# A change to a kernel

A Trainium2 kernel in raw Bass. Each change is traced through the code before it is run; then its result is given, and at the end why.

## The inputs

From the reference program:

~~~python
D_MODEL = 1024
BATCH = 1
SEQ = 256
DEPTH = 1
DEC_BATCH = 1
DEC_SEQ = 1024
PAST_LEN = 512
GRID_W = 64
D_MIX = D_MODEL
D_FOURIER = D_MIX // 2
N_FOURIER_GROUPS = 4
FOURIER_GROUP_W = D_FOURIER // N_FOURIER_GROUPS
D_RET = D_MIX - D_FOURIER
N_RET_HEADS = 4
HEAD_DIM = D_RET // N_RET_HEADS
CHUNK = 128
N_EXPERTS = 16
EC_CAPACITY_FACTOR = 2
D_EXPERT_FF = 2816
ROPE_BASE = 10000.0
EPS = 1e-6
D_IN_PROJ = D_FOURIER + 5 * D_RET
LOG_GAMMA_FWD = np.log(1.0 - 2.0 ** (-5.0 - np.arange(N_RET_HEADS))).astype(np.float32)
LOG_GAMMA_BWD = np.log(1.0 - 2.0 ** (-5.5 - np.arange(N_RET_HEADS))).astype(np.float32)
kernel_name = "hybrid_fnet_retention_ec_moe_diffusion_step"
_drawn_inputs = setup_inputs
def setup_inputs(seed: int = 0) -> dict:
    key = jax.random.key(seed)
    ks = jax.random.split(key, 20)
    f32 = jnp.float32
    nrm = lambda k, shape, s: jax.random.normal(k, shape, f32) * s
    return {
        "x_prompt": nrm(ks[0], (BATCH, SEQ, D_MODEL), 1.0),
        "x_sample": nrm(ks[1], (DEC_BATCH, DEC_SEQ, D_MODEL), 1.0),
        "state_ret": nrm(ks[2], (DEC_BATCH, DEPTH, 2, N_RET_HEADS, HEAD_DIM, HEAD_DIM), 0.5),
        "c": nrm(ks[3], (DEC_BATCH, D_MODEL), 1.0),
        "c_ctx": nrm(ks[4], (D_MODEL,), 1.0),
        "norm1_g": 1.0 + nrm(ks[5], (DEPTH, D_MODEL), 0.01),
        "norm2_g": 1.0 + nrm(ks[6], (DEPTH, D_MODEL), 0.01),
        "final_g": 1.0 + nrm(ks[7], (D_MODEL,), 0.01),
        "w_mod": nrm(ks[8], (DEPTH, D_MODEL, 6 * D_MODEL), D_MODEL ** -0.5),
        "b_mod": nrm(ks[9], (DEPTH, 6 * D_MODEL), 0.01),
        "w_in": nrm(ks[10], (DEPTH, D_MODEL, D_IN_PROJ), D_MODEL ** -0.5),
        "w_fmix": nrm(ks[11], (DEPTH, N_FOURIER_GROUPS, FOURIER_GROUP_W, FOURIER_GROUP_W), FOURIER_GROUP_W ** -0.5),
        "w_out": nrm(ks[12], (DEPTH, D_MIX, D_MODEL), D_MIX ** -0.5),
        "w_router": nrm(ks[13], (DEPTH, D_MODEL, N_EXPERTS), D_MODEL ** -0.5),
        "w_gate": nrm(ks[14], (DEPTH, N_EXPERTS, D_MODEL, D_EXPERT_FF), D_MODEL ** -0.5),
        "w_up": nrm(ks[15], (DEPTH, N_EXPERTS, D_MODEL, D_EXPERT_FF), D_MODEL ** -0.5),
        "w_down": nrm(ks[16], (DEPTH, N_EXPERTS, D_EXPERT_FF, D_MODEL), D_EXPERT_FF ** -0.5),
    }
def setup_inputs(seed=0):
    import zlib
    import numpy as np
    out = dict(_drawn_inputs(seed))
    spreads = {}
    factors = {'norm1_g': 4.282, 'norm2_g': 4.21, 'final_g': 5.737}
    for name, (base, spread) in spreads.items():
        noise = np.random.default_rng([zlib.crc32(name.encode()), seed]).standard_normal(out[name].shape)
        drawn = base * np.exp(spread * noise) if base else spread * noise
        out[name] = __import__('jax').numpy.asarray(drawn.astype(out[name].dtype))
    for name, factor in factors.items():
        out[name] = (out[name] * factor).astype(out[name].dtype)
    return out
~~~

## The kernel

This version passes the check below. Parts that the changes do not touch are left out, as marked.

~~~python
import numpy as np
import concourse.bass as bass
from concourse import mybir
from contextlib import ExitStack
F32 = mybir.dt.float32
F32R = mybir.dt.float32r
I32 = mybir.dt.int32
U32 = mybir.dt.uint32
ALU = mybir.AluOpType
ACT = mybir.ActivationFunctionType
AX = mybir.AxisListType
P = 128
D = 1024
NK = D // P
N_S, N_P = 1024, 256
N = N_S + N_P
TS, TP = N_S // P, N_P // P
T = TS + TP
H = 4
DIN = 3072
E = 16
FF = 2816
CS, CP = 2 * N_S // E, 2 * N_P // E
C = CS + CP
W_STEP = 256
STEPS = FF // W_STEP
# ... lines 27 to 64 left out
def build(nc, io, stop_after="G"):
    ctx = ExitStack()
    with ctx:
        def sem(name):
            sems.append(nc.alloc_semaphore(name=name))
            return sems[-1]
        sems = []
        def sb(name, shape, dt=F32, c=ctx):
            return c.enter_context(nc.sbuf_tensor(name, shape, dt))
        def ps(name, shape, c, dt=F32):
            return c.enter_context(nc.psum_tensor(name, shape, dt))
        catT = io["catT"] if "catT" in io else nc.dram_tensor("catT", [D, N], F32).ap()
# ... lines 77 to 79 left out
        ident = sb("ident", [P, P])
        vecT = sb("vecT", [P, 80])
        modT = sb("modT", [P, 6, NK, 2])
        scaleA = sb("scaleA", [P, 2, NK, 2])
# ... lines 84 to 86 left out
        def waits(eng, *pairs):
            pairs = [(sm, v if isinstance(v, int) else eng.to_reg(v)) for sm, v in pairs]
            eng.wait_ge(a_const, 16)
            for sm, v in pairs:
                eng.wait_ge(sm, v)
# ... lines 92 to 95 left out
        with ExitStack() as c:
            WR = 2
# ... lines 98 to 208 left out
        with ExitStack() as c:
            NG = 4
# ... lines 211 to 214 left out
            AT = sb("AT", [P, T, 2, P], F32, c)
# ... lines 216 to 232 left out
            yT = sb("yT", [P, 2, P], F32, c)
# ... lines 234 to 262 left out
            with nc.Block() as block:
# ... lines 264 to 309 left out
                def _(pe):
# ... lines 311 to 313 left out
                    def project(t, use, w, cols):
                        for k in range(NK):
                            for a, b in ((0, 0), (0, 1), (1, 0)):
                                mm = pe.matmul(proj[use % 2][:, 0:cols], hT[a][:, k, t * P:(t + 1) * P], w[b][:, k, :],
                                               start=(k == 0 and a == b), stop=(k == NK - 1 and a == 1))
                        mm.then_inc(b_proj, 1)
                    def body(h, last):
# ... lines 321 to 349 left out
                        for g in range(T + 3):
                            if g < T:
# ... lines 352 to 367 left out
                                for d in range(2):
                                    alone = (t, d) in ((TS, 0), (T - 1, 1))
                                    mm = pe.matmul(ops[g % 2][:, d * P:(d + 1) * P], AT[:, t, d, :],
                                                   p[:, t, 2 * P:3 * P], start=True, stop=alone)
                                    if not alone:
                                        mm = pe.matmul(ops[g % 2][:, d * P:(d + 1) * P], qTd[:, t, d, :],
# ... lines 374 to 382 left out
                def _(act):
                    for sm, n in ((b_hi, NG), (b_gate, 2), (b_trc, 1), (b_yc, 1)):
                        act.sem_inc(sm, n)
                    def split_hi(h, k, gates):
                        act.wait_ge(b_raw[k % NG], 16 * (4 * h + (2 if gates else 0) + k // NG + 1))
                        dst, cols = (wg[0], 256) if gates else (wq[0], 384)
# ... lines 389 to 392 left out
                    def body(h, last):
                        for s in range(T + 1):
                            if s < T:
# ... lines 396 to 398 left out
                                for d in range(2):
                                    op = act.activation(vdec[:, s % 2, d, :], p[:, s, 2 * P:3 * P], ACT.Copy,
                                                        scale=kdec[:, bass.ds(h, 1), d])
# ... lines 402 to 545 left out
        with ExitStack() as c:
            NG = 4
# ... lines 548 to 556 left out
            UT = sb("UT", [P, N], F32, c)
            Ue = sb("Ue", [P, 513], F32, c)
            Uo = sb("Uo", [P, 512], F32, c)
            Z = sb("Z", [P, 6, 2, P], F32, c)
# ... lines 561 to 574 left out
            with nc.Block() as block:
# ... lines 576 to 600 left out
                def _(pe):
                    def project(g):
                        pe.wait_ge(c_hi, NG + NK * g + NK)
                        pe.wait_ge(c_lo, NG + NK * g + NK)
                        for q, (a, b) in enumerate(token_groups):
                            pe.wait_ge(c_ut, 3 * g + q + 1)
                            for k in range(NK):
                                for i, j in ((0, 0), (0, 1), (1, 0)):
                                    mm = pe.matmul(up[q][:, 0:b - a], w[i][:, k, :], hT[j][:, k, a:b],
                                                   start=(k == 0 and i == j), stop=(k == NK - 1 and i == 1))
                            mm.then_inc(c_up, 1)
                    def mix(g):
                        m = M[:, bass.ds(g, 1), :, :].rearrange("p g a v -> p (g a) v")
                        pe.wait_ge(c_fold, g + 1)
                        for n in range(6):
                            pe.wait_ge((c_za, c_zd)[n % 2], 3 * g + n // 2 + 1)
                            if n < 4:
                                pe.matmul(zp[n % 2][:, 0:P], Ue[:, n * P:(n + 1) * P], m[:, 0, :], start=True, stop=True)
                                mm = pe.matmul(zp[n % 2][:, P:2 * P], Uo[:, n * P:(n + 1) * P], m[:, 1, :],
                                               start=True, stop=True)
                            else:
                                t = TS + n - 4
                                mm = pe.matmul(zp[n % 2][:, 0:2 * P], UT[:, t * P:(t + 1) * P], m, start=True, stop=True)
# ... lines 624 to 639 left out
                        for n in range(2):
                            for a in range(2):
                                mm = pe.matmul(pm[:, 0:N_P], Z[:, 4 + n, a, :], cdft[:, n, a, :],
# ... lines 643 to 645 left out
                    for g in range(H):
                        for a in range(2):
                            mm = pe.matmul(zp[g // 2][:, (g % 2 * 2 + a) * P:(g % 2 * 2 + a + 1) * P], chan[:, a, :],
# ... lines 649 to 660 left out
                def _(act):
# ... lines 662 to 679 left out
                    def finish(g):
                        act.wait_ge(c_pos, g + 1)
                        act.activation(Bs[:], pb[:], ACT.Copy).then_inc(c_bs, 1)
                        act.wait_ge(c_out, 16 * (g + 1))
                        act.activation(yf[:, 512:513], pm[:, 256:257], ACT.Copy)
                        act.activation(yf[:, N_S:N], pm[:, 0:N_P], ACT.Copy).then_inc(c_ya, 1)
                    split_hi(0)
                    for i in range(2):
                        act.wait_ge(c_m, 2 * i + 2)
                        act.activation(M[:, 2 * i:2 * i + 2, :, :].rearrange("p g a v -> p (g a v)"), zp[i][:],
                                       ACT.Copy).then_inc(c_mc, 1)
# ... lines 691 to 701 left out
                def _(dve):
                    for sm, n in ((c_lo, NG), (c_zd, 1), (c_yd, 1)):
                        dve.sem_inc(sm, n)
                    def split_lo(g):
                        for k in range(NK):
                            dve.wait_ge(c_hi, NG + NK * g + k + 1)
                            dve.tensor_tensor(w[1][:, k, :], raw[:, k % NG, :], w[0][:, k, :].bitcast(F32),
                                              ALU.subtract).then_inc(c_lo, 1)
# ... lines 710 to 718 left out
                    def finish(g):
                        dve.wait_ge(c_bs, g + 1)
                        dve.wait_ge(c_out, 16 * (g + 1))
                        dve.tensor_tensor(yf[:, 0:512], pa[:], Bs[:], ALU.add)
                        dve.tensor_tensor(yf[:, 1023:512:-1], pa[:, 1:512], Bs[:, 1:512], ALU.subtract).then_inc(c_yd, 1)
# ... lines 724 to 728 left out
                        tiles(g)
                        dve.wait_ge(c_row, g + 1)
                        fold(g + 1)
                        finish(g)
                    tiles(H - 1)
                    finish(H - 1)
        stack_h.close()
# ... lines 736 to 748 stand in the diff
            x1 = sb("x1", [P, 2, D], F32, c)
            xn = sb("xn", [P, 2, D], F32, c)
            h2T = sb("h2T", [P, 2, NK, P], F32, c)
            sq = sb("sqD", [P, D], F32, c)
            ss = sb("ss", [P, 2, 1], F32, c)
            rs = sb("rsD", [P, 2, 1], F32, c)
            wr = sb("wr", [P, NK, E], F32, c)
            ops = [ps(f"opsD{i}", [P, 1024], c) for i in range(2)]
            trs = ps("trs", [P, 1024], c)
            lg = ps("lg", [P, 512], c)
            d_raw = [sem(f"d_raw{i}") for i in range(NW)]
            d_wr, d_cat, d_x = sem("d_wr"), [sem("d_cat0"), sem("d_cat1")], [sem("d_res0"), sem("d_res1")]
            d_hi, d_lo, d_ones, d_diag, d_bc, d_bcc = (sem("d_hi"), sem("d_lo"), sem("d_ones"), sem("d_diag"),
                                                       sem("d_bc"), sem("d_bcc"))
# ... lines 763 to 780 left out
            with nc.Block() as block:
                @block.sync
                def _(sp):
                    for sm in d_st:
                        sp.sem_inc(sm, 32)
# ... lines 786 to 792 left out
                    def step(n, slot):
                        if inside(n, 0):
                            if not isinstance(n, int) or n >= 2:
                                sp.wait_ge(d_x1, n - 1)
                            if isinstance(n, int) and n >= TS:
                                src = io["x_prompt"][0, (n - TS) * P:(n - TS + 1) * P, :]
                            else:
                                src = io["x_sample"][0, bass.ds(n * P, P), :]
                            sp.dma_start(xt[:, slot, :], src).then_inc(d_x[slot], 16)
                        if inside(n, 2) and (not isinstance(n, int)):
# ... lines 803 to 807 left out
                        if inside(n, -1):
                            sp.wait_ge(d_xn, n)
                            for dst, src in ((acc, x1), (xn2, xn)):
                                sp.dma_start(dst[bass.ds((n - 1) * P, P), :], src[:, 1 - slot, :]).then_inc(d_st[1 - slot], 16)
                    schedule(sp, step)
                    for sm in d_st:
                        sp.wait_ge(sm, 32 + 32 * T // 2)
                @block.tensor
                def _(pe):
                    pe.sem_inc(d_mm, 2)
# ... lines 818 to 828 stand in the diff
                        if inside(n, 0):
                            pe.wait_ge(d_clo, 2 + n + 1)
                            pe.wait_ge(d_gx, n + 1)
                            for half in range(2):
                                for k in range(NK):
                                    for a, b in ((0, 0), (0, 1), (1, 0)):
                                        mm = pe.matmul(ops[slot][:, half * 512:(half + 1) * 512], ca[a][:, slot, k, :],
                                                       wo[b][:, k, half * 512:(half + 1) * 512],
                                                       start=(k == 0 and a == b), stop=(k == NK - 1 and a == 1))
                            mm.then_inc(d_mm, 1)
                        if inside(n, -2):
# ... lines 840 to 842 left out
                            for k in range(NK):
                                mm = pe.transpose(trs[:, k * P:(k + 1) * P], xn[:, slot, k * P:(k + 1) * P], ident[:])
                            mm.then_inc(d_tr, 1)
                            pe.wait_ge(d_h2, 1 + t + 1)
                            pe.wait_ge(d_lc, t + 1)
                            for k in range(NK):
                                mm = pe.matmul(lg[:, 0:E], h2T[:, slot, k, :], wr[:, k, :], start=(k == 0), stop=(k == NK - 1))
                            mm.then_inc(d_lg, 1)
                    schedule(pe, step)
                @block.scalar
                def _(act):
                    for sm, n in ((d_chi, 2), (d_h2, 1), (d_lc, 1)):
                        act.sem_inc(sm, n)
# ... lines 856 to 865 stand in the diff
                        act.activation(ca[0][:, slot, :, :], rawc[:, slot, :, :], ACT.Copy).then_inc(d_chi, 1)
                    split(0, 0)
                    def step(n, slot):
                        if inside(n, 1):
                            split(n + 1, 1 - slot)
                        if inside(n, -1):
                            act.wait_ge(d_x1, n)
                            act.activation(sq[:], x1[:, 1 - slot, :], ACT.Square,
                                           accum_out=ss[:, 1 - slot, :]).then_inc(d_sq, 1)
                        if inside(n, -2):
# ... lines 876 to 878 left out
                            for k in range(NK):
                                op = act.activation(h2T[:, slot, k, :], trs[:, k * P:(k + 1) * P], ACT.Identity,
                                                    bias=modT[:, 3, k, r:r + 1], scale=scaleA[:, 1, k, r:r + 1])
                            op.then_inc(d_h2, 1)
                            waits(act, (d_lg, 2 + t + 1))
                            act.activation(L[:, bass.ds(t, 1), :], lg[:, 0:E].unsqueeze(1), ACT.Copy).then_inc(d_lc, 1)
                    schedule(act, step)
                @block.vector
                def _(dve):
# ... lines 888 to 903 stand in the diff
                                          ALU.subtract).then_inc(d_clo, 1)
                    split(0, 0)
                    def step(n, slot):
                        if inside(n, 1):
                            split(n + 1, 1 - slot)
                        if inside(n, -1):
# ... lines 910 to 916 stand in the diff
                    schedule(dve, step)
                @block.gpsimd
                def _(gp):
                    def step(n, slot):
                        if inside(n, -1):
                            t, at = n - 1, 1 - slot
                            gp.wait_ge(d_x[at], 8 * (t - at) + 16)
                            gp.wait_ge(d_gx, 2 + t + 1)
                            gp.tensor_tensor(x1[:, at, :], x1[:, at, :], xt[:, at, :], ALU.add).then_inc(d_x1, 1)
                            waits(gp, (d_sq, t + 1))
                            gp.tensor_scalar(ss[:, at, :], ss[:, at, :], 1.0 / D, EPS, ALU.mult, ALU.add).then_inc(d_ms, 1)
                            gp.wait_ge(d_ms, t + 1)
                            gp.tensor_tensor(rs[:, at, :], ss[:, at, :], nhalf[:, 0:1], ALU.pow).then_inc(d_rs, 1)
# ... lines 930 to 932 left out
        with ExitStack() as c:
            mx = sb("mx", [P, T], F32, c)
            sm_ = sb("sm", [P, T], F32, c)
            affP = sb("affP", [P, TS, 48], F32, c)
            top = sb("top", [48, N_S], F32, c)
            vals = sb("topv", [48, P], F32, c)
            idxu = sb("topi", [48, P], U32, c)
            idxf = sb("idxf", [48, P], F32, c)
            tb = ps("tb", [48, 1024], c)
            ti, tv = ps("ti", [P, 512], c), ps("tv", [P, 512], c)
            e_v, e_exp, e_aff, e_tb, e_t, e_f, e_tt, e_dbg = (sem("e_v"), sem("e_exp"), sem("e_aff"), sem("e_tb"),
                                                            sem("e_t"), sem("e_f"), sem("e_tt"), sem("e_dbg"))
            ROUNDS = CS // 8
            with nc.Block() as block:
# ... lines 947 to 951 left out
                def _(pe):
                    pe.wait_ge(e_aff, 1)
                    for t in range(TS):
                        mm = pe.transpose(tb[:, t * P:(t + 1) * P], affP[:, t, :], ident[:])
                    mm.then_inc(e_tb, 1)
                    pe.wait_ge(e_f, 2)
                    pe.transpose(ti[:, 0:48], idxf[:], ident[0:48, 0:48])
                    pe.transpose(tv[:, 0:48], vals[:], ident[0:48, 0:48]).then_inc(e_tt, 1)
                @block.vector
                def _(dve):
                    count = [0]
                    def own(op):
                        count[0] += 1
                        op.then_inc(e_v, 1)
                        dve.wait_ge(e_v, count[0])
                    own(dve.tensor_reduce(mx[:], L[:], AX.X, ALU.max))
                    own(dve.tensor_tensor(L[:], L[:], mx[:].unsqueeze(2).broadcast_to([P, T, E]), ALU.subtract))
                    own(dve.memset(affP[:], -1.0))
                    dve.wait_ge(e_exp, 1)
                    own(dve.tensor_reduce(sm_[:], L[:], AX.X, ALU.add))
                    own(dve.reciprocal(sm_[:], sm_[:]))
                    rcp = sm_[:].unsqueeze(2).broadcast_to([P, T, E])
                    dve.tensor_tensor(affP[:, :, 0:E], L[:, 0:TS, :], rcp[:, 0:TS, :], ALU.mult)
                    dve.tensor_tensor(affP[:, 0:TP, 32:48], L[:, TS:T, :], rcp[:, TS:T, :], ALU.mult).then_inc(e_aff, 1)
                    dve.wait_ge(e_tb, 1)
                    own(dve.tensor_copy(top[:], tb[:]))
                    for n in range(ROUNDS):
                        v = vals[:, 8 * n:8 * n + 8]
                        own(dve.max(v, top[:]))
# ... lines 981 to 988 stand in the diff
                    dve.tensor_copy(gT[:], tv[:, 0:48]).then_inc(e_t, 1)
                if "vals" in io:
                    @block.sync
                    def _(sp):
                        sp.wait_ge(e_t, 1)
                        sp.dma_start(io["vals"], vals[:]).then_inc(e_dbg, 16)
                        sp.dma_start(io["idx"], idxf[:]).then_inc(e_dbg, 16)
# ... lines 996 to 999 left out
        with ExitStack() as c:
            RING = 3
            G_, U_, D_ = 0, 1, 2
            raw = sb("rawW", [P, RING, 3, NK * W_STEP], F32, c)
            wGU = [[sb(f"w{n}_{x}", [P, NK, W_STEP], F32R, c) for x in ("hi", "lo")] for n in "GU"]
            wD = [sb(f"wD_{x}", [P, 2, 2, D], F32R, c) for x in ("hi", "lo")]
            X = sb("X", [P, NK, 2 * C], F32R, c)
            xm = sb("xm", [P, NK, C], F32, c)
# ... lines 1008 to 1021 stand in the diff
            f_gl, f_ga, f_sg = sem("f_gl"), sem("f_ga"), sem("f_sg")
# ... lines 1023 to 1031 stand in the diff
            wu_ = io["w_up"][0].rearrange("e (k p) f -> p e k f", p=P)
            wd_ = io["w_down"][0].rearrange("e (s f p) d -> p e s f d", p=P, f=2)
            pair = lambda t, e: t[:].rearrange("p (a e) -> p a e", e=E)[:, 0:3:2, bass.ds(e, 1)]
            def experts(eng, body):
                body(0, True, False)
                with eng.Fori(1, E - 1) as e:
                    body(e, False, False)
                body(E - 1, False, True)
            def raw_ready(eng, kind, e, i):
                eng.wait_ge(f_raw[kind][i % RING], 16 * (USES[i % RING] * e + i // RING + 1))
            def split_part(kind, i, half, part):
                a, b = half * NK * W_STEP // 2, (half + 1) * NK * W_STEP // 2
                if kind == D_:
                    dst = wD[part][:, i % 2, half, :]
                else:
                    dst = wGU[kind][part][:, half * NK // 2:(half + 1) * NK // 2, :].rearrange("p k f -> p (k f)")
                return dst, raw[:, i % RING, kind, a:b]
            def lo_half(eng, kind, e, i, half):
                eng.wait_ge(f_hi[kind], 2 * (STEPS * e + i) + half + 1)
                (hi, src), (lo, _) = split_part(kind, i, half, 0), split_part(kind, i, half, 1)
                eng.tensor_tensor(lo, src, hi.bitcast(F32), ALU.subtract).then_inc(f_lo[kind], 1)
            def following(e, i):
                return (e, i + 1) if i + 1 < STEPS else (e + 1, 0)
            with nc.Block() as block:
                @block.sync
                def _(sp):
                    def body(e, first, last):
                        for i in range(STEPS):
                            s = STEPS * e + i
                            for kind in (G_, U_, D_):
                                if not first or i >= RING:
                                    back = RING if i >= RING else STEPS + i - LAST[i]
                                    sp.wait_ge(f_lo[kind], 2 * (s - back + 1))
                                dst = raw[:, i % RING, kind, :]
                                if kind == D_:
                                    sp.dma_start(dst.rearrange("p (f d) -> p f d", f=2),
                                                 wd_[:, bass.ds(e, 1), i, :, :].rearrange("p e f d -> p (e f) d")
                                                 ).then_inc(f_raw[kind][i % RING], 16)
                                else:
                                    src = (wg_, wu_)[kind][:, bass.ds(e, 1), :, i * W_STEP:(i + 1) * W_STEP]
                                    sp.dma_start(dst.rearrange("p (k f) -> p k f", k=NK),
                                                 src.rearrange("p e k f -> p (e k) f")).then_inc(f_raw[kind][i % RING], 16)
                    experts(sp, body)
# ... lines 1075 to 1081 stand in the diff
                                pe.wait_ge(f_lo[kind], 2 * s + (1 if k == 0 else 2))
                            for f in range(2):
                                hi, lo = (wGU[kind][x][:, k, f * P:(f + 1) * P] for x in range(2))
                                pe.matmul(out[:, f, 0:2 * C], hi, X[:, k, :], start=(k == 0), stop=False,
# ... lines 1086 to 1146 stand in the diff
                            dst, src = split_part(kind, i, half, 0)
                            act.activation(dst, src, ACT.Copy).then_inc(f_hi[kind], 1)
                    def x_hi(e):
                        act.wait_ge(f_xm, NK * (e + 1))
# ... lines 1151 to 1164 stand in the diff
                    def body(e, first, last):
                        for i in range(STEPS):
                            s, n = STEPS * e + i, following(e, i)
                            end = last and i == STEPS - 1
                            act.wait_ge(f_g, s + 1)
                            act.activation(gl[:], psG[:, :, C:2 * C], ACT.Copy).then_inc(f_gl, 1)
                            if not end:
# ... lines 1172 to 1179 stand in the diff
                                hi(U_, *n)
                            if i == STEPS - 1 and not last:
                                x_hi(e + 1)
# ... lines 1183 to 1203 stand in the diff
                            a, b = half * NK // 2, (half + 1) * NK // 2
# ... lines 1205 to 1222 stand in the diff
                    x_lo(0)
                    def body(e, first, last):
                        for i in range(STEPS):
                            s, n = STEPS * e + i, following(e, i)
                            end = last and i == STEPS - 1
                            if i == 0 and not last:
                                dve.tensor_copy(gi[:].unsqueeze(2), pair(idxT, e + 1)).then_inc(f_gi, 1)
                            dve.wait_ge(f_gl, s + 1)
                            dve.tensor_tensor(ga[:], psG[:, :, 0:C], gl[:], ALU.add).then_inc(f_ga, 1)
                            if i == 0 and not first:
                                take_y(e)
                            for half in range(2):
                                if not end:
                                    lo_half(dve, G_, *n, half)
                            dve.wait_ge(f_d, s + (1 if i else 2))
                            raw_ready(dve, D_, e, i)
                            for half in range(2):
# ... lines 1240 to 1245 stand in the diff
                            dve.wait_ge(f_hl, s + 1)
                            dve.tensor_tensor(hf[:], sg[:], ua[:], ALU.mult).then_inc(f_hf, 1)
# ... lines 1248 to 1265 stand in the diff
                    def gather(e):
                        waits(gp, (f_gi, e + 1))
                        for r, n in ((0, CS), (1, CP)):
# ... lines 1269 to 1275 stand in the diff
                    gather(0)
# ... lines 1277 to 1291 stand in the diff
        with ExitStack() as c:
            xf = sb("xf", [P, T, D], F32, c)
            gf = sb("gf", [P, D], F32, c)
            sq = sb("sqG", [P, 2, D], F32, c)
            ss, rs = sb("ssG", [P, T], F32, c), sb("rsG", [P, T], F32, c)
            g_g, g_x = sem("g_g"), a_x
            g_sq, g_ms, g_rs, g_y, g_out = sem("g_sq"), sem("g_ms"), sem("g_rs"), sem("g_y"), sem("g_out")
            with nc.Block() as block:
                @block.sync
                def _(sp):
                    for t in range(T):
                        sp.dma_start(xf[:, t, :], acc[t * P:(t + 1) * P, :]).then_inc(g_x[t], 16)
                        if t == 0:
                            sp.dma_start(gf[:], io["final_g"].rearrange("(a d) -> a d", a=1).broadcast_to([P, D])
                                         ).then_inc(g_g, 16)
                    for t in range(T):
                        sp.wait_ge(g_y, t + 1)
                        dst = (io["y_sample"][0, t * P:(t + 1) * P, :] if t < TS else
                               io["y_prompt"][0, (t - TS) * P:(t - TS + 1) * P, :])
                        sp.dma_start(dst, xf[:, t, :]).then_inc(g_out, 16)
# ... lines 1312 to 1320 left out
                def _(gp):
                    for t in range(T):
                        gp.wait_ge(g_sq, t + 1)
                        gp.tensor_scalar(ss[:, t:t + 1], ss[:, t:t + 1], 1.0 / D, EPS, ALU.mult, ALU.add).then_inc(g_ms, 1)
# ... lines 1325 to 1327 left out
                def _(dve):
                    dve.wait_ge(g_g, 16)
                    for t in range(T):
                        dve.wait_ge(g_rs, t + 1)
                        dve.scalar_tensor_tensor(xf[:, t, :], xf[:, t, :], rs[:, t:t + 1], gf[:], ALU.mult,
                                                 ALU.mult).then_inc(g_y, 1)
_OUT = [("y_prompt", (1, N_P, D)), ("y_sample", (1, N_S, D)), ("state_out", (1, 1, 2, H, P, P))]
def kernel(x_prompt, x_sample, state_ret, c, c_ctx, norm1_g, norm2_g, final_g, w_mod, b_mod,
# ... lines 1336 to 1343 left out
    io = {k[3:]: nc.dram_tensor(k, v.shape, mybir.dt.from_np(v.dtype), kind="ExternalInput").ap() for k, v in arrays.items()}
    for k, shape in _OUT:
        io[k] = nc.dram_tensor(k, shape, F32, kind="ExternalOutput").ap()
# ... lines 1347 to 1350 left out
~~~

## The check

Each version is built for the chip and then run in the instruction-level simulator with its race detector on. The run must end, and the outputs must be finite and agree with the reference within bounds. A version can fail by a data race, a semaphore race, a deadlock, NaN or inf, wrong values, a read of memory that it has not written, or a refusal by the build. The simulator fills memory that was never written with NaN and refuses most reads of bytes that still belong to an earlier tile. The race detector takes semaphore waits and drains, with what follows from them, as order. Queue order serves between TensorE's matmuls and transposes, except in the row-tile case below; on another engine it does not order a compute instruction's write after an earlier compute instruction's read, whatever the distance. It also counts as data races, when nothing orders them, two engines on one PSUM bank and 32-partition quadrant, reads included; two matmuls from different row tiles of one tiling mode into one bank and quadrant; and two Pool instructions in which different Q7 cores both read or both write the same 16 partitions, the cores being counted from each operand's start partition. A wait on an engine's compute instruction covers its earlier compute instructions. Most reads of SBUF or PSUM bytes last written under another tensor's name are refused, padding included.

## Change 1, to the kernel above

~~~diff
--- before.py
+++ after.py
@@ -736,13 +736,13 @@
         if stop_after == "C":
             return
         L = sb("L", [P, T, E])
+        gates = [sb("gate1", [P, 2, D]), sb("gate2", [P, 2, D])]
         with ExitStack() as c:
             NW = 2
             rawo = sb("rawo", [P, NW, D], F32, c)
             wo = [sb("wo_hi", [P, NK, D], F32R, c), sb("wo_lo", [P, NK, D], F32R, c)]
             ones = sb("ones", [P, P], F32, c)
             diag = sb("diag", [P, 2, P], F32, c)
-            gate1 = sb("gate1", [P, 2, NK, P], F32, c)
             rawc = sb("rawc", [P, 2, NK, P], F32, c)
             ca = [sb("cat_hi", [P, 2, NK, P], F32R, c), sb("cat_lo", [P, 2, NK, P], F32R, c)]
             xt = sb("xt", [P, 2, D], F32, c)
@@ -818,11 +818,13 @@
                     pe.sem_inc(d_tr, 2)
                     pe.sem_inc(d_lg, 2)
                     pe.wait_ge(d_ones, 1)
-                    for n in range(2 * NK):
+                    for n in range(4 * NK):
+                        if n >= 2 * NK:
+                            pe.wait_ge(d_bcc, n // NK - 1)
                         pe.wait_ge(d_diag, n + 1)
-                        pe.matmul(ops[n // NK][:, n % NK * P:(n % NK + 1) * P], ones[:], diag[:, n % 2, :],
+                        pe.matmul(ops[n // NK % 2][:, n % NK * P:(n % NK + 1) * P], ones[:], diag[:, n % 2, :],
                                   start=True, stop=True).then_inc(d_bc, 1)
-                    pe.wait_ge(d_bcc, 2)
+                    pe.wait_ge(d_bcc, 4)
                     pe.wait_ge(d_lo, NK)
                     pe.wait_ge(d_wr, 16)
                     def step(n, slot):
@@ -856,10 +858,9 @@
                     for k in range(NK):
                         act.wait_ge(d_raw[k % NW], 16 * (k // NW + 1))
                         act.activation(wo[0][:, k, :], rawo[:, k % NW, :], ACT.Copy).then_inc(d_hi, 1)
-                        if k in (3, 7):
-                            act.wait_ge(d_bc, NK * (k // 4 + 1))
-                            act.activation(gate1[:, k // 4, :, :].rearrange("p k c -> p (k c)"), ops[k // 4][:],
-                                           ACT.Copy).then_inc(d_bcc, 1)
+                        if k % 2:
+                            act.wait_ge(d_bc, NK * (k // 2 + 1))
+                            act.activation(gates[k // 4][:, k // 2 % 2, :], ops[k // 2 % 2][:], ACT.Copy).then_inc(d_bcc, 1)
                     def split(m, slot):
                         act.wait_ge(d_cat[slot], 8 * (m - slot) + 16)
                         act.wait_ge(d_mm, m + 1)
@@ -888,16 +889,17 @@
                     dve.sem_inc(d_clo, 2)
                     dve.sem_inc(d_gx, 2)
                     dve.memset(ones[:], 1.0).then_inc(d_ones, 1)
-                    for n in range(2 * NK):
+                    for n in range(4 * NK):
                         if n >= 2:
                             dve.wait_ge(d_bc, n - 1)
-                        dve.tensor_scalar(diag[:, n % 2, :], ident[:], modT[:, 2, n % NK, n // NK:n // NK + 1], None,
+                        which, r = (2, 5)[n // (2 * NK)], n // NK % 2
+                        dve.tensor_scalar(diag[:, n % 2, :], ident[:], modT[:, which, n % NK, r:r + 1], None,
                                           ALU.mult).then_inc(d_diag, 1)
                     for k in range(NK):
                         dve.wait_ge(d_hi, k + 1)
                         dve.tensor_tensor(wo[1][:, k, :], rawo[:, k % NW, :], wo[0][:, k, :].bitcast(F32),
                                           ALU.subtract).then_inc(d_lo, 1)
-                    dve.wait_ge(d_bcc, 2)
+                    dve.wait_ge(d_bcc, 4)
                     def split(m, slot):
                         dve.wait_ge(d_chi, 2 + m + 1)
                         dve.tensor_tensor(ca[1][:, slot, :, :], rawc[:, slot, :, :], ca[0][:, slot, :, :].bitcast(F32),
@@ -910,7 +912,7 @@
                             t, r, at = n - 1, group(n, -1), 1 - slot
                             dve.wait_ge(d_mm, 2 + t + 1)
                             dve.wait_ge(d_st[at], 16 * (t - at) + 32)
-                            dve.tensor_tensor(x1[:, at, :], ops[at][:], gate1[:, r, :, :].rearrange("p k c -> p (k c)"),
+                            dve.tensor_tensor(x1[:, at, :], ops[at][:], gates[0][:, r, :],
                                               ALU.mult).then_inc(d_gx, 1)
                             dve.wait_ge(d_rs, t + 1)
                             dve.tensor_scalar(xn[:, at, :], x1[:, at, :], rs[:, at, :], None, ALU.mult).then_inc(d_xn, 1)
@@ -981,8 +983,8 @@
                         own(dve.max_index(idxu[:, 8 * n:8 * n + 8], v, top[:]))
                         if n < ROUNDS - 1:
                             own(dve.match_replace(top[:], v, top[:], -1.0))
-                    dve.tensor_copy(idxf[:], idxu[:]).then_inc(e_f, 1)
-                    dve.wait_ge(e_f, 1)
+                    own(dve.tensor_copy(idxf[:], idxu[:]))
+                    dve.tensor_copy(vals[32:48, CP:2 * CP], vals[32:48, 0:CP]).then_inc(e_f, 1)
                     dve.tensor_scalar(idxf[32:48, :], idxf[32:48, :], float(N_S), None, ALU.add).then_inc(e_f, 1)
                     dve.wait_ge(e_tt, 1)
                     dve.tensor_copy(idxT[:], ti[:, 0:48])
@@ -1008,14 +1010,15 @@
             hid = sb("hid", [P, 2, 2, 2 * C], F32R, c)
             gl, ga, sg = sb("gl", [P, 2, C], F32, c), sb("ga", [P, 2, C], F32, c), sb("sg", [P, 2, C], F32, c)
             ul, ua, hf = sb("ul", [P, 2, C], F32, c), sb("ua", [P, 2, C], F32, c), sb("hf", [P, 2, C], F32, c)
-            gate2 = sb("gate2", [P, NK, C], F32, c)
-            yT = sb("yTF", [P, NK, C], F32, c)
+            yp = sb("yp", [CP, D], F32, c)
             xg = [sb("xgS", [CS, D], F32, c), sb("xgP", [CP, D], F32, c)]
             ys = [sb("ysS", [CS, D], F32, c), sb("ysP", [CP, D], F32, c)]
             gi, si = sb("gi", [P, 2], I32, c), sb("si", [P, 2], I32, c)
             gc = sb("gc", [P, 2], F32, c)
             psG, psU = ps("psG", [P, 2, 512], c), ps("psU", [P, 2, 512], c)
-            psY, misc = ps("psY", [P, 3, 512], c), ps("misc", [P, 512], c)
+            psS = ps("psS", [CS, 2, 512], c)
+            psP = ps("psP", [2 * CP, 2, 512], c)
+            XT = slice(2 * C, 3 * C)
             f_raw = [[sem(f"f_raw{n}{j}") for j in range(RING)] for n in "GUD"]
             f_hi, f_lo = [sem(f"f_hi{n}") for n in "GUD"], [sem(f"f_lo{n}") for n in "GUD"]
             f_g, f_u, f_d = sem("f_g"), sem("f_u"), sem("f_d")
@@ -1023,9 +1026,8 @@
             f_ul, f_ua, f_hf = sem("f_ul"), sem("f_ua"), sem("f_hf")
             f_hh, f_hl = sem("f_hh"), sem("f_hl")
             f_gi, f_si, f_got, f_xt, f_xm = sem("f_gi"), sem("f_si"), sem("f_got"), sem("f_xt"), sem("f_xm")
-            f_xh, f_x, f_yc, f_yt, f_ys, f_sc = (sem("f_xh"), sem("f_x"), sem("f_yc"), sem("f_yt"), sem("f_ys"),
-                                                 sem("f_sc"))
-            f_free = sem("f_free")
+            f_xh, f_x, f_yp, f_ys, f_sc = sem("f_xh"), sem("f_x"), sem("f_yp"), sem("f_ys"), sem("f_sc")
+            f_sum, f_free = sem("f_sum"), sem("f_free")
             USES = [len(range(j, STEPS, RING)) for j in range(RING)]
             LAST = [max(range(j, STEPS, RING)) for j in range(RING)]
             wg_ = io["w_gate"][0].rearrange("e (k p) f -> p e k f", p=P)
@@ -1075,7 +1077,7 @@
                 @block.tensor
                 def _(pe):
                     pe.sem_inc(f_d, 2)
-                    def gate_or_up(kind, out, e, i, done):
+                    def gate_or_up(kind, out, e, i):
                         s = STEPS * e + i
                         for k in range(NK):
                             if k in (0, NK // 2):
@@ -1086,61 +1088,53 @@
                                           skip_group_check=True)
                                 mm = pe.matmul(out[:, f, 0:C], lo, X[:, k, 0:C], start=False, stop=(k == NK - 1),
                                                skip_group_check=True)
-                        mm.then_inc(done, 1)
+                        return mm
                     def down(e, i):
                         s = STEPS * e + i
                         pe.wait_ge(f_lo[D_], 2 * s + 2)
                         pe.wait_ge(f_hl, 1 + s + 1)
                         if i == 0:
-                            pe.wait_ge(f_yc, e + 1)
-                        for d in range(NK):
-                            at = d % 3 * C
-                            for f in range(2):
-                                for w, h in ((0, 0), (0, 1), (1, 0)):
-                                    mm = pe.matmul(psY[:, d // 3, at:at + C], wD[w][:, i % 2, f, d * P:(d + 1) * P],
-                                                   hid[:, i % 2, f, h * C:(h + 1) * C],
-                                                   start=(i == 0 and f == 0 and w == h and d % 3 == 0),
+                            pe.wait_ge(f_ys, e + 1)
+                        for f in range(2):
+                            h = hid[:, i % 2, f, :]
+                            latent_hi, latent_lo, context_hi, context = (h[:, 0:CS], h[:, C + CP:2 * C],
+                                                                         h[:, CS:C], h[:, CS:C + CP])
+                            for w, out, x in ((0, psS, latent_hi), (0, psS, latent_lo), (0, psP, context),
+                                              (1, psS, latent_hi), (1, psP[0:CP], context_hi)):
+                                for half in range(2):
+                                    mm = pe.matmul(out[:, half, :], x, wD[w][:, i % 2, f, half * 512:(half + 1) * 512],
+                                                   start=(i == 0 and f == 0 and w == 0 and x is not latent_lo),
                                                    stop=(i == STEPS - 1 and f == 1 and w == 1), skip_group_check=True)
                         mm.then_inc(f_d, 1)
-                    def x_unit(k, xs, yu):
-                        if k == 0:
-                            pe.wait_ge(f_got, 4 * xs + 32)
-                        if not isinstance(xs, int) or xs:
-                            pe.wait_ge(f_xm, xs)
-                        if yu is not None:
-                            pe.wait_ge(f_ys, 1 + yu)
-                        pe.transpose(misc[:, 0:CS], xg[0][:, k * P:(k + 1) * P], ident[:])
-                        pe.transpose(misc[:, CS:C], xg[1][:, k * P:(k + 1) * P], ident[0:CP, 0:CP]).then_inc(f_xt, 1)
+                    def transpose_rows(k, bank):
+                        out = psU[:, bank, XT]
+                        pe.transpose(out[:, 0:CS], xg[0][:, k * P:(k + 1) * P], ident[:])
+                        return pe.transpose(out[:, CS:C], xg[1][:, k * P:(k + 1) * P], ident[0:CP, 0:CP])
+                    pe.wait_ge(f_got, 32)
                     for k in range(NK):
-                        x_unit(k, k, None)
-                    def y_transposes(d, e, i):
-                        pe.wait_ge(f_yc, e + 1)
-                        pe.wait_ge(f_xm, NK * E if isinstance(e, int) else NK * (e + 1) + max(0, i - 3))
-                        pe.wait_ge(f_ys, 1 + NK * (e - 1) + d)
-                        pe.transpose(misc[:, 0:P], yT[:, d, 0:CS], ident[:])
-                        pe.transpose(misc[0:CP, P:2 * P], yT[:, d, CS:C], ident[:]).then_inc(f_yt, 1)
+                        if k >= 2:
+                            pe.wait_ge(f_xm, k - 1)
+                        transpose_rows(k, k % 2).then_inc(f_xt, 1)
                     def body(e, first, last):
                         for i in range(STEPS):
                             s = STEPS * e + i
                             if i == 0:
                                 pe.wait_ge(f_x, 2 * e + 2)
                             pe.wait_ge(f_ga, s + 1)
-                            gate_or_up(G_, psG, e, i, f_g)
-                            if 1 <= i <= NK and not first:
-                                y_transposes(i - 1, e, i)
+                            gate_or_up(G_, psG, e, i).then_inc(f_g, 1)
                             pe.wait_ge(f_ua, s + 1)
-                            gate_or_up(U_, psU, e, i, f_u)
-                            if i >= 3 and not last:
-                                x_unit(i - 3, NK * (e + 1) + i - 3, None if first else NK * (e - 1) + min(i, NK))
+                            mm = gate_or_up(U_, psU, e, i)
+                            if i >= STEPS - NK and not last:
+                                if i == STEPS - NK:
+                                    pe.wait_ge(f_got, 32 * (e + 2))
+                                mm = transpose_rows(i - (STEPS - NK), 0)
+                            mm.then_inc(f_u, 1)
                             if i:
                                 down(e, i - 1)
                         down(e, STEPS - 1)
                     experts(pe, body)
-                    for d in range(NK):
-                        y_transposes(d, E, STEPS)
                 @block.scalar
                 def _(act):
-                    act.sem_inc(f_ys, 1)
                     def hi(kind, e, i):
                         raw_ready(act, kind, e, i)
                         for half in range(2):
@@ -1151,14 +1145,9 @@
                         for half in range(2):
                             a, b = half * NK // 2, (half + 1) * NK // 2
                             act.activation(X[:, a:b, 0:C], xm[:, a:b, :], ACT.Copy).then_inc(f_xh, 1)
-                    def y_scale(d, e):
-                        act.wait_ge(f_yt, NK * (e - 1) + d + 1)
-                        if d == 0:
-                            act.wait_ge(f_free, e)
-                            act.wait_ge(f_si, e)
-                        act.activation(ys[0][:, d * P:(d + 1) * P], misc[:, 0:P], ACT.Copy, scale=gc[:, 0:1])
-                        act.activation(ys[1][:, d * P:(d + 1) * P], misc[0:CP, P:2 * P], ACT.Copy,
-                                       scale=gc[0:CP, 1:2]).then_inc(f_ys, 1)
+                    def take_low(e):
+                        act.wait_ge(f_d, 2 + STEPS * e)
+                        act.activation(yp[:].rearrange("p (a d) -> p a d", a=2), psP[CP:2 * CP, :, :], ACT.Copy).then_inc(f_yp, 1)
                     hi(G_, 0, 0)
                     hi(U_, 0, 0)
                     x_hi(0)
@@ -1172,8 +1161,8 @@
                                 hi(G_, *n)
                             act.wait_ge(f_ga, 1 + s + 1)
                             act.activation(sg[:], ga[:], ACT.Silu).then_inc(f_sg, 1)
-                            if 1 <= i <= NK and not first:
-                                y_scale(i - 1, e)
+                            if i == 0 and not first:
+                                take_low(e)
                             act.wait_ge(f_u, s + 1)
                             act.activation(ul[:], psU[:, :, C:2 * C], ACT.Copy).then_inc(f_ul, 1)
                             if not end:
@@ -1183,21 +1172,18 @@
                             act.wait_ge(f_hf, s + 1)
                             act.activation(hid[:, i % 2, :, 0:C], hf[:], ACT.Copy).then_inc(f_hh, 1)
                     experts(act, body)
-                    for d in range(NK):
-                        y_scale(d, E)
+                    take_low(E)
                 @block.vector
                 def _(dve):
-                    for sm in (f_ga, f_ua, f_hl, f_yc):
+                    for sm in (f_ga, f_ua, f_hl, f_ys):
                         dve.sem_inc(sm, 1)
                     dve.tensor_copy(gi[:].unsqueeze(2), pair(idxT, 0)).then_inc(f_gi, 1)
-                    for r, a, b in ((0, 0, CS), (1, CS, C)):
-                        dve.tensor_copy(gate2[:, :, a:b], modT[:, 5, :, r].unsqueeze(2).broadcast_to([P, NK, b - a]))
-                    def x_mod(k, xs):
-                        dve.wait_ge(f_xt, xs + 1)
+                    def x_mod(k, bank):
+                        src = psU[:, bank, XT]
                         for r, a, b in ((0, 0, CS), (1, CS, C)):
-                            op = dve.tensor_scalar(xm[:, k, a:b], misc[:, a:b], scaleA[:, 1, k, r:r + 1],
+                            op = dve.tensor_scalar(xm[:, k, a:b], src[:, a:b], scaleA[:, 1, k, r:r + 1],
                                                    modT[:, 3, k, r:r + 1], ALU.mult, ALU.add)
-                        op.then_inc(f_xm, 1)
+                        return op
                     def x_lo(e):
                         for half in range(2):
                             dve.wait_ge(f_xh, 2 * e + half + 1)
@@ -1205,18 +1191,23 @@
                             dve.tensor_tensor(X[:, a:b, C:2 * C], xm[:, a:b, :], X[:, a:b, 0:C].bitcast(F32),
                                               ALU.subtract).then_inc(f_x, 1)
                     def take_y(e):
-                        dve.wait_ge(f_d, 2 + STEPS * e)
-                        six = psY[:, 0:2, 0:3 * C].rearrange("p b (q c) -> p b q c", q=3)
-                        dve.tensor_tensor(yT[:, 0:6, :].rearrange("p (b q) c -> p b q c", q=3), six,
-                                          gate2[:, 0:6, :].rearrange("p (b q) c -> p b q c", q=3), ALU.mult)
-                        dve.tensor_tensor(yT[:, 6:8, :], psY[:, 2, 0:2 * C].rearrange("p (q c) -> p q c", q=2),
-                                          gate2[:, 6:8, :], ALU.mult).then_inc(f_yc, 1)
-                    def for_scatter(e):
                         dve.wait_ge(f_free, e)
                         dve.tensor_copy(si[:].unsqueeze(2), pair(idxT, e - 1))
                         dve.tensor_copy(gc[:].unsqueeze(2), pair(gT, e - 1)).then_inc(f_si, 1)
+                        dve.wait_ge(f_si, e)
+                        dve.wait_ge(f_d, 2 + STEPS * e)
+                        g2 = [gates[1][0:n, r, :].rearrange("p (a d) -> p a d", a=2) for r, n in ((0, CS), (1, CP))]
+                        dve.scalar_tensor_tensor(ys[0][:].rearrange("p (a d) -> p a d", a=2), psS[:], gc[:, 0:1], g2[0],
+                                                 ALU.mult, ALU.mult)
+                        dve.wait_ge(f_yp, e)
+                        yp_ = yp[:].rearrange("p (a d) -> p a d", a=2)
+                        dve.tensor_tensor(yp_, psP[0:CP, :, :], yp_, ALU.add).then_inc(f_sum, 1)
+                        dve.wait_ge(f_sum, e)
+                        dve.scalar_tensor_tensor(ys[1][:].rearrange("p (a d) -> p a d", a=2), yp_, gc[0:CP, 1:2], g2[1],
+                                                 ALU.mult, ALU.mult).then_inc(f_ys, 1)
                     for k in range(NK):
-                        x_mod(k, k)
+                        dve.wait_ge(f_xt, k + 1)
+                        x_mod(k, k % 2).then_inc(f_xm, 1)
                     for kind in (G_, U_):
                         for half in range(2):
                             lo_half(dve, kind, 0, 0, half)
@@ -1240,6 +1231,8 @@
                                 dst, src = split_part(D_, i, half, 0)
                                 dve.tensor_copy(dst, src).then_inc(f_hi[D_], 1)
                             dve.wait_ge(f_ul, s + 1)
+                            if i >= STEPS - NK and not last:
+                                x_mod(i - (STEPS - NK), 0).then_inc(f_xm, 1)
                             dve.tensor_tensor(ua[:], psU[:, :, 0:C], ul[:], ALU.add).then_inc(f_ua, 1)
                             dve.wait_ge(f_ua, 1 + s + 1)
                             dve.wait_ge(f_sg, s + 1)
@@ -1248,18 +1241,15 @@
                             for half in range(2):
                                 if not end:
                                     lo_half(dve, U_, *n, half)
-                            if i == 0 and not first:
-                                for_scatter(e)
-                            if i >= 3 and not last:
-                                x_mod(i - 3, NK * (e + 1) + i - 3)
                             if i == STEPS - 1 and not last:
                                 x_lo(e + 1)
                             dve.wait_ge(f_hh, s + 1)
-                            dve.tensor_tensor(hid[:, i % 2, :, C:2 * C], hf[:], hid[:, i % 2, :, 0:C].bitcast(F32),
-                                              ALU.subtract).then_inc(f_hl, 1)
+                            for dst, a, b in ((C, CS, C), (C + CP, 0, CS)):
+                                op = dve.tensor_tensor(hid[:, i % 2, :, dst:dst + b - a], hf[:, :, a:b],
+                                                       hid[:, i % 2, :, a:b].bitcast(F32), ALU.subtract)
+                            op.then_inc(f_hl, 1)
                     experts(dve, body)
                     take_y(E)
-                    for_scatter(E)
                 @block.gpsimd
                 def _(gp):
                     gp.sem_inc(f_free, 1)
@@ -1269,7 +1259,7 @@
                             gp.indirect_dma_start(xg[r][:], None, xn2[:], bass.IndirectOffsetOnAxis(ap=gi[0:n, r:r + 1], axis=0)
                                                   ).then_inc(f_got, 16)
                     def scatter(e):
-                        waits(gp, (f_ys, 1 + NK * e))
+                        waits(gp, (f_ys, 1 + e))
                         for r, n in ((0, CS), (1, CP)):
                             gp.indirect_dma_start(acc[:], bass.IndirectOffsetOnAxis(ap=si[0:n, r:r + 1], axis=0), ys[r][:], None,
                                                   compute_op=ALU.add).then_inc(f_sc, 16)
@@ -1277,15 +1267,17 @@
                     def body(e, first, last):
                         for i in range(STEPS):
                             if i == 0 and not last:
-                                gp.wait_ge(f_xt, NK * (e + 1))
+                                gp.wait_ge(f_xt, NK)
+                                if not first:
+                                    gp.wait_ge(f_u, STEPS * e)
                                 gather(e + 1)
                             for half in range(2):
                                 lo_half(gp, D_, e, i, half)
-                            if i == NK + 1 and not first:
+                            if i == 0 and not first:
                                 scatter(e)
-                        if not first:
-                            gp.wait_ge(f_sc, 32 * e)
-                            gp.sem_inc(f_free, 1)
+                            if i == 2 and not first:
+                                gp.wait_ge(f_sc, 32 * e)
+                                gp.sem_inc(f_free, 1)
                     experts(gp, body)
                     scatter(E)
                     gp.wait_ge(f_sc, 32 * E)
~~~

### Trace

1. The hunks, in order.
 - Phase D allocation: `gates` (two [P,2,D]) becomes outer SBUF, and `gate1` goes.
 - Phase D PE: the broadcast loop grows from 16 to 32 matmuls, with a `d_bcc` wait from n=16; the closing wait becomes 4.
 - Phase D ACT: four `ops` copies at odd k instead of two at k=3 and 7.
 - Phase D DVE: 32 `diag` builds and a closing `d_bcc` wait of 4; `x1` uses `gates[0]`.
 - Phase E: `idxf` is ordered through `own`, and a copy inside `vals[32:48]` is added.
 - Phase F allocation: `gate2`, `yT`, `psY` and `misc` go; `yp`, `psS`, `psP` and the slice `XT` of `psU` come. `f_yc` and `f_yt` go; `f_yp` and `f_sum` come.
 - Phase F PE: `down` is token-major, and the transposes of `xg` go into `psU`.
 - Phase F ACT: `take_low` replaces `y_scale`.
 - Phase F DVE: new `take_y`; `x_mod` moves; the low parts of `hid` are laid out anew.
 - Phase F Pool: new waits before the gather, scatter at i=0, `f_free` at i=2.

2. Broadcast contents. DVE uses `which, r = (2, 5)[n // (2 * NK)], n // NK % 2`: n=0..7 gives (2,0), 8..15 (2,1), 16..23 (5,0), 24..31 (5,1). PE writes `ops[n // NK % 2]`: 0, 1, 0, 1. ACT at k=1,3,5,7 copies to `gates[k // 4][:, k // 2 % 2, :]`, which is gates[0] r=0, gates[0] r=1, gates[1] r=0, gates[1] r=1, from `ops` 0,1,0,1, with `d_bc` waits 8, 16, 24, 32. Indices and values agree. `diag` slot n%2 is rewritten after `d_bc` reaches n-1, so matmul n-2 has read it.

3. Is `ops` protected on reuse? PE waits `d_bcc` for `n // NK - 1`: n=16..23 wants 1, the copy of ops[0] at k=1; n=24..31 wants 2, the copy of ops[1] at k=3. No bank is overwritten before it is read. The question left is whether those copies can happen in time.

4. What ACT needs before k=3. Its loop runs `act.wait_ge(d_raw[k % NW], 16 * (k // NW + 1))` with `NW = 2`. k=0 needs d_raw[0]>=16 and k=1 needs d_raw[1]>=16, the first loads of both slots. At k=1 it waits d_bc>=8, copies, and d_bcc=1. k=2 needs d_raw[0]>=32, the second load into `rawo` slot 0.

5. What lets that second load start? Slot 0 still has a reader, DVE's `dve.tensor_tensor(wo[1][:, k, :], rawo[:, k % NW, :], ...)` at k=0, with `d_lo` as its signal. The sync lines with the loads are left out. Still, the first version passes the race detector, so the reload must be ordered after that read; DVE's read comes after the whole `diag` loop in its stream. A reload without that order would itself be a race. Either way, the load into slot 0 for k=2 follows DVE's first `lo` instruction.

6. DVE by hand. Each n>=2 needs d_bc>=n-1. After PE matmuls 0..23, d_bc=24. DVE passes n=24 (needs 23) and n=25 (needs 24). At n=26 it needs d_bc>=25, which is PE matmul n=24. DVE stands inside the `diag` loop and has issued no `lo`.

7. PE by hand. Matmuls 0..15 need only `diag`. For 16..23, d_bcc=1 is enough, and ACT gives it at k=1. At n=24 PE needs `24 // 8 - 1` = 2. The second increment of `d_bcc` is ACT's at k=3, behind k=2.

8. The cycle: PE n=24 waits for ACT's k=3 copy; ACT waits at k=2 for the reload of `rawo` slot 0; the reload waits for DVE's lo at k=0; DVE waits at n=26 for PE n=24. `d_bcc` has no other incrementer in the printed lines. No timing avoids it, since every edge is a required count. Before the change PE had no `d_bcc` wait inside its 16-matmul loop, so DVE left its `diag` loop with no help from ACT.

9. Space in phase F, per partition. raw 73728, wGU 32768, wD 32768, X 10240, xm 5120, hid 5120, six small ones 7680, yp 4096, xg 8192, ys 8192: 187904. `gates` 16384 gives 204288. The known outer tensors (ident 512, vecT 320, modT 384, scaleA 128, L 640, idxT and gT about 384) plus gi/si/gc 24 bring 206680. The SBUF page of the Trainium skill puts the usable room near 208 KiB, 212992 bytes, so about 6 KB remains for the outer tensors left out. PSUM is psG, psU, psS, psP, two banks each: 8.

10. Phase E. The `vals[32:48, CP:2 * CP]` copy reads columns 0:32, written by `max`, each one awaited by `own`. `e_f` still reaches 2. Closed.

11. `down`. `hid` holds hi in 0:160, context low in 160:192, latent low in 192:320; the slices `h[:, C + CP:2 * C]` and `h[:, CS:C + CP]` match. The start flag falls once per bank on `psS` (latent_hi) and on the 64-row `psP` matmul, which clears both quadrants. Context low times weight hi sits in rows 32:64 and `take_low` fetches it. The sum is complete.

12. `psU` transposes. XT is 320:480 of a 512 bank. They follow the U matmuls and precede `f_u`; DVE reads them after `f_ul`, before `f_ua`, which PE awaits. In the prologue, bank k%2 is rewritten after f_xm>=k-1. Whether the group check minds these transposes beside columns C:2C that got no stop, the Trainium skill does not say; no verdict rests on it.

13. Handshakes in F. Gather(e+1) waits f_u>=11e, the last transpose of the old `xg`. take_y(e) waits f_free>=e: 1 at first, then one per body 1..15, giving 16 for take_y(16). The rewrite of `gc` after its own earlier read is ordered through f_ys, scatter, f_sc and f_free. PE's `f_ys` wait covers ACT's read of `psP`, because DVE waited `f_yp`. No cycle appears there.

14. Weighing. Phases A to C are unchanged, and F's arithmetic and handshakes hold up. The phase D cycle of step 8 comes before any of them at run time and is certain on every schedule. The forecast is a hang in phase D, PE at broadcast matmul 24, DVE at diag 26 and ACT at weight block 2; a build refusal for hidden space is a small remainder.

Verdict before the run: it deadlocks (chance of passing: 3 in 100).

### Result

The version deadlocked.

~~~text
DeadlockException: Deadlock detected!
simulate(): machine quiescent with 26 timeline(s) still parked — deadlock:
  core 0 I-4965: parked on SemWait { wait: SyncWait { sync_type: semaphore, id: 177, ant_name: Some("d_lo"), wait_mode: sem_ge_imm, wait_value: Some(1), wait_reg: None }, receive_overhead_ns: 0 }
  core 0 I-5122: parked on SemWait { wait: SyncWait { sync_type: semaphore, id: 181, ant_name: Some("d_bcc"), wait_mode: sem_ge_imm, wait_value: Some(2), wait_reg: None }, receive_overhead_ns: 12 }
  core 0 I-5599: parked on SemWait { wait: SyncWait { sync_type: semaphore, id: 169, ant_name: Some("d_raw0"), wait_mode: sem_ge_imm, wait_value: Some(32), wait_reg: None }, receive_overhead_ns: 8 }
  core 0 I-5819: parked on SemWait { wait: SyncWait { sync_type: semaphore, id: 180, ant_name: Some("d_bc"), wait_mode: sem_ge_imm, wait_value: Some(25), wait_reg: None }, receive_overhead_ns: 7 }
[cut]
~~~

## Trying a fix

Step 8 found this cycle: d_bcc at 2 is PE's wait at n=24, d_raw0 at 32 is ACT's at k=2, d_bc at 25 is DVE's at n=26, and d_lo at 1 is likely the left-out reload. The copies must precede ACT's weight waits.

~~~diff
--- before.py
+++ after.py
@@ -856,10 +856,10 @@
                     for sm, n in ((d_chi, 2), (d_h2, 1), (d_lc, 1)):
                         act.sem_inc(sm, n)
+                    for q in range(4):
+                        act.wait_ge(d_bc, NK * (q + 1))
+                        act.activation(gates[q // 2][:, q % 2, :], ops[q % 2][:], ACT.Copy).then_inc(d_bcc, 1)
                     for k in range(NK):
                         act.wait_ge(d_raw[k % NW], 16 * (k // NW + 1))
                         act.activation(wo[0][:, k, :], rawo[:, k % NW, :], ACT.Copy).then_inc(d_hi, 1)
-                        if k % 2:
-                            act.wait_ge(d_bc, NK * (k // 2 + 1))
-                            act.activation(gates[k // 4][:, k // 2 % 2, :], ops[k // 2 % 2][:], ACT.Copy).then_inc(d_bcc, 1)
                     def split(m, slot):
                         act.wait_ge(d_cat[slot], 8 * (m - slot) + 16)
~~~

The four copies now need only d_bc at 8, 16, 24 and 32, and PE needs only d_bcc and the diagonals, so DVE leaves its loop and supplies d_lo. Order, slots and the total of four are unchanged, and no space is added. The remaining risk is a fault in phase F that the hang hid: its PSUM transposes, the partition-shifting copy in take_low, or the group rules. The handshakes there count out, so a pass is likely. Chance of passing: 83 in 100.

The patched version passed the check.

The run confirms the cycle and the patch; the patched version was not run on a chip. The patch cures the hang but adds order: ACT's first weight block now waits for all 32 broadcasts, an overlap given up. "The copies must precede ACT's weight waits" is too strong: two copies ahead of k=2 let PE and DVE finish their loops, and the other two could stay at k=5 and k=7. The sync lines with the reload guard are left out: the message shows a wait for `d_lo` at 1 parked, but not which engine holds it, so that link of the cycle is inferred.

## Why change 1 failed

The deciding counts come from the code: an engine held at a wait issues nothing that stands behind it, and each of these counts is required. A chip would hang too (not run); the hang page of the Trainium skill lists unsatisfiable semaphore waits as a cause. Before the change, PE's 16 matmuls had no wait on ACT inside them, so DVE could always leave its loop and start the low parts.

The trace in hindsight. The forecast was right, and for the true cause. Steps 4 to 8 decided it and hold. Step 5 inferred the reload guard from left-out sync lines; the parked wait on `d_lo` supports it.

The space total in step 9, recounted as 206680 bytes, left hidden tensors open; the program reached simulation, so the build accepted the space. The patched version keeps the transposes of step 12, so the group check of this simulator accepts them. Steps 10, 11 and 13 also concern code that the patch leaves alone, and it passed.

To carry over. When a loop gains a wait on a consumer of its results, follow back the waits that the consumer passes before it gives that signal. If one of them needs work that an engine taking part in the loop issues only after steps that stand behind the new wait, the engines deadlock. Here that work is DVE's first low part, which stands behind its whole `diag` loop.
